# A change to a kernel

A Trainium2 kernel in raw Bass. Each change is traced through the code before it is run; then its result is given, and at the end why.

## The inputs

From the reference program:

~~~python
D_MODEL = 1024
BATCH = 1
SEQ = 256
DEPTH = 2
CTX_LEN = 256
GRID_W = 64
HEAD_DIM = 64
A_Q_HEADS = 6
A_KV_HEADS = 2
F_GROUPS = 4
F_GROUP_CH = 64
C_Q_HEADS = 6
C_KV_HEADS = 2
WINDOW = 128
Q_BLOCK = 128
ROPE_THETA = 10000.0
AXIS_ROT = HEAD_DIM // 2
D_FF = -(-8 * D_MODEL // (3 * 256)) * 256
NORM_EPS = 1e-6
NEG_INF = -1e30
Q_A_W = A_Q_HEADS * HEAD_DIM
KV_A_W = A_KV_HEADS * HEAD_DIM
F_W = F_GROUPS * F_GROUP_CH
Q_C_W = C_Q_HEADS * HEAD_DIM
KV_C_W = C_KV_HEADS * HEAD_DIM
IN_WIDTH = Q_A_W + 2 * KV_A_W + F_W + Q_C_W + 2 * KV_C_W
MIX_WIDTH = Q_A_W + F_W + Q_C_W
NEG_INF_2 = -1e30
FORCE_SCORE = 1e6
DA_HEADS = 4
DA_HEAD_DIM = 64
DA_V_DIM = 2 * DA_HEAD_DIM
SSM_HEADS = 8
SSM_HEAD_DIM = 64
SSM_D_INNER = SSM_HEADS * SSM_HEAD_DIM
SSM_GROUPS = 2
SSM_STATE = 128
SSM_CONV = 4
SSM_CHUNK = 256
SSM_CONV_CH = SSM_D_INNER + 2 * SSM_GROUPS * SSM_STATE
NSA_HEADS = 8
NSA_KV_GROUPS = 2
NSA_HEAD_DIM = 64
NSA_CMP_BLOCK = 32
NSA_CMP_STRIDE = 16
NSA_SEL_BLOCK = 64
def setup_inputs(seed=0):
    out = dict(first_inputs(seed))
    for name, value in second_inputs(seed + 1).items():
        if name != "x":
            out[name + "_2"] = value
    return out
def setup_inputs(seed=0):
    import zlib
    import numpy as np
    out = dict(_drawn_inputs(seed))
    spreads = {}
    factors = {'g_mix': 2.932,
     'q_norm': 2.96,
     'k_norm': 3.81,
     'sink': 64.0,
     'nsa_q_gain_2': 4.528,
     'nsa_k_gain_2': 5.41,
     'mla_cq_gain_2': 3.252,
     'mla_qn_gain_2': 3.255,
     'mla_qr_gain_2': 3.277,
     'mla_kn_gain_2': 3.705,
     'mla_kr_gain_2': 4.889}
    for name, (base, spread) in spreads.items():
        noise = np.random.default_rng([zlib.crc32(name.encode()), seed]).standard_normal(out[name].shape)
        drawn = base * np.exp(spread * noise) if base else spread * noise
        out[name] = jnp.asarray(drawn.astype(out[name].dtype))
    for name, factor in factors.items():
        out[name] = (out[name] * factor).astype(out[name].dtype)
    return out
~~~

## The kernel

This version passes the check below. Parts that the changes do not touch are left out, as marked.

~~~python
import math
import numpy as np
import concourse.bass as bass
from concourse import mybir
F32 = mybir.dt.float32
F32R = mybir.dt.float32r
U32 = mybir.dt.uint32
ALU = mybir.AluOpType
ACT = mybir.ActivationFunctionType
AX_X = mybir.AxisListType.X
P = 128
T = 256
NT = T // P
D = 1024
KT = D // P
# ... lines 16 to 23 left out
PIECE = KT * P
PC = 256
A_COLS = 1536
O_COLS = 1752
# ... lines 28 to 31 left out
    at, where = 0, {}
# ... lines 33 to 51 left out
        self.sem, self.base = nc.alloc_semaphore(name), 0
    def __call__(self, n):
        return self.sem, self.base + n
    def passed(self, n):
        self.base += n
# ... lines 57 to 66 left out
class Program:
    def __init__(self, nc, ap):
        self.nc, self.ap = nc, ap
        def sb(name, *shape):
            return nc.alloc_sbuf_tensor(name, [P, *shape], F32)
# ... lines 72 to 81 left out
        self.projc = sb("projc", NT, A_COLS)
# ... lines 83 to 95 left out
        self.wH = nc.alloc_sbuf_tensor("w_hi", [P, 3, PIECE], F32R)
        self.wL = nc.alloc_sbuf_tensor("w_lo", [P, 3, PIECE], F32R)
        work_at = nc.sbuf_base
        self.work = sb("work", 3072)
        self.srcL2 = nc.alloc_sbuf_tensor_at("src_lo2", [P, KT, T], F32R, offset=work_at + 4 * 1024)
        gates_at = nc.sbuf_base
        self.gates = sb("gates", 2, D)
        self.xnH = nc.alloc_sbuf_tensor_at("xn_hi", [P, NT, D], F32R, offset=gates_at)
        self.cols = sb("cols", N_COLS)
# ... lines 105 to 110 left out
        self.wide = self.rows[:, N_ROWS1:N_ROWS1 + KT * 32].rearrange("p (k j) -> p k j", k=KT)
# ... lines 112 to 121 left out
        self.side = sb("side", KT, NE)
# ... lines 123 to 126 left out
        self.psum = nc.alloc_psum_tensor("bank", [P, 8, 512], F32)
        self.ps = [self.psum[:, i, :] for i in range(8)]
# ... lines 129 to 133 left out
        self.w_lo = [Signal(nc, f"w_lo{i}") for i in range(3)]
        self.w_used = [Signal(nc, f"w_used{i}") for i in range(3)]
# ... lines 136 to 140 left out
    def sig(self, name):
        if name not in self.names:
            self.names[name] = Signal(self.nc, name)
        return self.names[name]
# ... lines 145 to 170 left out
    def load_stream(self, sp, riders=()):
        s = self.streams[self.stream_at]
        g0, c0 = self.used, self.preloaded
# ... lines 174 to 200 left out
def keep_warm(p, pe, bank, n):
    for i in range(n):
        pe.matmul(bank[:, 0:P], p.ident[:, :], p.ident[:, :], start=i == 0, stop=i == n - 1)
# ... lines 204 to 231 left out
def rider_product(p, pe, n):
    ready, kept, turned, added = rider_signals(p)
    pe.wait_ge(p.rider_loaded[n % 2].sem, 16 * (n // 2 + 1))
    if n >= 2:
        pe.wait_ge(added.sem, n - 1)
    w = p.rider[n % 2].rearrange("p (k n) -> p k n", k=KT)
    for k in range(KT):
        j = 32 * (k % 4)
        mm = pe.matmul(p.ps[6 + n % 2][j:j + 32, 0:PC], p.wide[:, k, :], w[:, k, :], start=k < 4, stop=k >= 4)
    mm.then_inc(ready.sem, 1)
def rider_keep(p, dve, n):
    ready, kept, turned, added = rider_signals(p)
    dve.wait_ge(ready.sem, n + 1)
    dve.tensor_copy(p.part[:, n % 2, :], p.ps[6 + n % 2][:, 0:PC]).then_inc(kept.sem, 1)
def rider_turn(p, pe, n):
    ready, kept, turned, added = rider_signals(p)
    pe.wait_ge(kept.sem, n + 1)
    for i in range(2):
        mm = pe.matmul(p.ps[6 + n % 2][:, PC + 2 * i:PC + 2 * i + 2], p.part[:, n % 2, i * P:i * P + P], p.sums,
                       start=True, stop=True)
    mm.then_inc(turned.sem, 1)
def rider_add(p, dve, n):
    ready, kept, turned, added = rider_signals(p)
# ... lines 255 to 277 left out
def spread_act(p, act, gates):
    for hf in range(2):
        act.wait_ge(*p.sig("gate_rows")(hf + 1))
        act.activation(gates[:, hf * 512:hf * 512 + 512], p.ps[6 + hf][:, :],
                       ACT.Copy).then_inc(p.sig("gate_spread").sem, 1)
# ... lines 283 to 286 left out
def adaln(p, loads, ahead):
# ... lines 288 to 292 left out
    ready, kept_v, kept_a = p.sig("ada_chunk_ready"), p.sig("ada_kept_dve"), p.sig("ada_kept_act")
# ... lines 294 to 298 left out
    with nc.Block(no_gpsimd_drain=True) as block:
# ... lines 300 to 303 left out
        def _(act):
            act.activation(p.small[:, 16:32], cT, ACT.Exp, scale=-1.0).then_inc(silu_e.sem, 1)
            start_loads(p, act, loads)
            for c in range(1, n, 2):
                act.wait_ge(*ready(c + 1))
                act.activation(part[:, c * PC:c * PC + PC], p.ps[c % 4][:, 0:PC], ACT.Copy).then_inc(kept_a.sem, 1)
# ... lines 310 to 315 left out
        def _(pe):
# ... lines 317 to 322 left out
            for c in range(n):
# ... lines 324 to 332 left out
                mm.then_inc(ready.sem, 1)
                pe.wait_ge(*ready(c + 1))
# ... lines 335 to 341 left out
        def _(dve):
# ... lines 343 to 350 left out
            for c in range(0, n, 2):
                dve.wait_ge(*ready(c + 1))
                dve.tensor_copy(part[:, c * PC:c * PC + PC], p.ps[c % 4][:, 0:PC]).then_inc(kept_v.sem, 1)
# ... lines 354 to 376 left out
def norm_rows(p, chain, eng, src, gains, junk, on_pool=False):
    parts, tiles, heads, n = src.shape
    first = 224 if on_pool else 0
    st = p.small[:, first:first + tiles * heads]
# ... lines 381 to 399 left out
def rope_rows(chain, eng, src, cos, sin, tmp):
# ... lines 401 to 403 left out
    def wide(t):
# ... lines 405 to 411 left out
def rope(chain, dve, src, cos, sin, tmp):
# ... lines 413 to 416 left out
    def wide(t, k):
# ... lines 418 to 427 left out
        self.order, self.ready = tuple(range(KT)), tuple(range(1, KT + 1))
        self.stats = 0 if ahead else 2 if final is not None else 1
class Ahead:
    def __init__(self, rows, at, loads=0, wait=1, late=False):
        self.rows, self.at, self.loads, self.wait, self.late = rows, at, loads, wait, late
    def root(self, p, pool):
        rsqrts(p, pool, [NT], first=36)
    def step(self, p, chain, dve, c):
        st = p.small[:, 36:36 + NT]
        if c == self.at:
# ... lines 438 to 443 left out
            dve.tensor_scalar(st, st, 1.0 / D, EPS, ALU.mult, ALU.add).then_inc(p.meansq.sem, 1)
# ... lines 445 to 453 left out
        self.order = tuple(ks) + (() if mix is None else (3, 4))
        counts = [j + 1 for j, (sources, _) in enumerate(groups) for _ in range(len(sources) // NT)]
        self.ready = tuple(counts) + (() if mix is None else (len(groups) + 1, len(groups) + 2))
# ... lines 457 to 461 left out
def normed_dve(p, dve, f, split):
    normed, squared, turned, kept_v, kept_a, hi, lo, final = front_signals(p)
    chain = Chain(dve, p.sig("dve_chain"))
    st, h = p.small[:, 0:NT], h_tiles(p)
    def root(n):
        chain(dve.tensor_tensor_reduce(out=p.work[:, 0:D], in0=f.rows[:, 0, :], in1=f.rows[:, 0, :], scale=1.0,
                                       scalar=0.0, op0=ALU.mult, op1=ALU.add, accum_out=st[:, 0:1]))
        dve.wait_ge(*squared(n))
        dve.tensor_scalar(st, st, 1.0 / D, EPS, ALU.mult, ALU.add).then_inc(p.meansq.sem, 1)
# ... lines 471 to 565 left out
def turned_act(p, act, f, split, loads=()):
# ... lines 567 to 569 left out
    for j in range(len(f.groups)):
        act.wait_ge(*turned(j + 1))
        bank, high, low = turned_tiles(p, f, j)
        act.activation(high, bank, ACT.Copy).then_inc(hi.sem, 1)
# ... lines 574 to 579 left out
def turned_dve(p, dve, f, split):
# ... lines 581 to 587 left out
    for j in range(len(f.groups)):
        dve.wait_ge(*hi(j + 1))
        bank, high, low = turned_tiles(p, f, j)
        dve.tensor_tensor(low, bank, high.bitcast(F32), ALU.subtract).then_inc(lo.sem, 1)
# ... lines 592 to 634 left out
def turn(p, groups):
    turned, kept_v, kept_a = p.sig("group_turned"), p.sig("group_kept_dve"), p.sig("group_kept_act")
    n = len(groups)
    with p.nc.Block(no_gpsimd_drain=True) as block:
# ... lines 639 to 648 left out
        def _(dve):
            for j in range(0, n, 2):
                sources, dst = groups[j]
                dve.wait_ge(*turned(j + 1))
                dve.tensor_copy(dst, p.ps[j % 4][0:sources[0].shape[1], 0:dst.shape[1]]).then_inc(kept_v.sem, 1)
# ... lines 654 to 663 left out
def products(pe, out, pairs, start, stop):
    n = len(pairs)
    for i, ((ah, al), (bh, bl)) in enumerate(pairs):
        pe.matmul(out, ah, bh, start=start and i == 0, stop=False, skip_group_check=True)
        pe.matmul(out, ah, bl, start=False, stop=False, skip_group_check=True)
        mm = pe.matmul(out, al, bh, start=False, stop=stop and i == n - 1, skip_group_check=True)
    return mm
def split_side_hi(p, act):
    act.activation(p.sideH[:], p.side[:], ACT.Copy).then_inc(p.sig("side_hi").sem, 1)
def split_side_lo(p, dve):
    dve.wait_ge(*p.sig("side_hi")(1))
    dve.tensor_tensor(p.sideL[:], p.side[:], p.sideH[:].bitcast(F32), ALU.subtract).then_inc(p.sig("side_lo").sem, 1)
def side_product(p, pe, bank):
    mm = products(pe, bank[0:NE, 0:T],
                  [((p.sideH[:, k, :], p.sideL[:, k, :]), (p.srcH[:, k, :], p.srcL[:, k, :])) for k in range(KT)],
                  True, True)
    mm.then_inc(p.sig("side_ready").sem, 1)
def side_keep(p, dve, bank):
    dve.wait_ge(*p.sig("side_ready")(1))
    dve.tensor_copy(p.work[0:NE, 2560:2560 + T], bank[0:NE, 0:T]).then_inc(p.sig("side_kept").sem, 1)
def side_turn(p, pe, bank):
    pe.wait_ge(*p.sig("side_kept")(1))
    for t in range(NT):
        mm = pe.transpose(bank[:, t * NE:t * NE + NE], p.work[0:NE, 2560 + t * P:2560 + t * P + P], p.ident[0:NE, 0:NE])
    mm.then_inc(p.sig("side_turned").sem, 1)
def side_passed(p):
    for name in ("side_ready", "side_kept", "side_turned"):
        p.sig(name).passed(1)
def linear(p, front, n_tok, n_feat=0, out=None, out_feat=None, residual=None, gate=None, side=None,
           out_at=None, loads=(), front_loads=(), beside=None, split=False,
           riders=(), after=None, inline=None, tail=0, ahead=None):
    nc = p.nc
# ... lines 696 to 701 stand in the diff
    front_begins(p, front)
    pairs_of_banks = 3 if riders or gate is not None or side is not None else 4
    at = {}
    for m, r in riders:
        at.setdefault(m, []).append(r)
    diag = p.work[:, 1024:2048]
    with nc.Block(no_gpsimd_drain=True) as block:
# ... lines 709 to 712 left out
        def _(pool):
            if is_norm:
                rsqrts(p, pool, [NT] * front.stats)
            if ahead is not None and not ahead.late:
                ahead.root(p, pool)
            if beside is not None:
                beside(pool, taken)
# ... lines 720 to 722 left out
        def _(act):
            def high(q):
                g, b = g0 + q // 2, q % 3
                if q % 2 == 0:
                    p.wait_chunk(act, g)
                if q >= 3:
                    act.wait_ge(*p.w_used[b](q // 3))
                act.activation(p.wH[:, b, :], p.ring[:, g % RING, (q % 2) * PIECE:(q % 2 + 1) * PIECE],
                               ACT.Copy).then_inc(p.w_hi[b].sem, 1)
            (normed_act if is_norm else turned_act)(p, act, front, high, front_loads)
# ... lines 733 to 739 stand in the diff
                high(q)
            end_loads(p, act, tuple(front_loads) + tuple(loads))
# ... lines 742 to 796 stand in the diff
            def low(q):
                g, b = g0 + q // 2, q % 3
                dve.wait_ge(*p.w_hi[b](q // 3 + 1))
                ins = dve.tensor_tensor(p.wL[:, b, :], p.ring[:, g % RING, (q % 2) * PIECE:(q % 2 + 1) * PIECE],
                                        p.wH[:, b, :].bitcast(F32), ALU.subtract)
                ins.then_inc(p.w_lo[b].sem, 1)
                if q % 2:
                    dve.wait_ge(*p.w_lo[b](q // 3 + 1))
                    dve.sem_inc(p.slot_free.sem, 1)
            if gate is not None:
                spread_dve(p, dve, gate, diag)
            (normed_dve if is_norm else turned_dve)(p, dve, front, low)
            for q in range(2, min(4, 2 * n)):
                low(q)
            for c in range(n):
# ... lines 812 to 835 stand in the diff
                    rider_add(p, dve, r)
                for r in at.get(c, ()):
                    rider_keep(p, dve, r)
                if c == split_at and split:
                    split_side_lo(p, dve)
                if side is not None and c == n - 3:
                    side_keep(p, dve, p.ps[6])
                if inline is not None:
                    inline(dve, chain, c)
                if ahead is not None:
                    ahead.step(p, chain, dve, c)
            if after is not None:
                after(chain, dve)
# ... lines 849 to 856 stand in the diff
    if gate is not None:
        spread_passed(p)
    if split:
        p.sig("side_hi").passed(1)
        sided.passed(1)
    for b in range(3):
        k = len(range(b, 2 * n, 3))
        for s in (p.w_hi[b], p.w_lo[b], p.w_used[b]):
# ... lines 865 to 867 left out
def ffn(p, front, residual, gate=None, loads=(), riders=(), after=None, ahead=None):
    nc = p.nc
    n, g0 = FC, p.used
    GATE, UP, DOWN = 0, 1, 2
    th_ready, z_ready, a_ready = p.sig("ffn_tanh"), p.sig("ffn_z"), p.sig("ffn_a_ready")
    act_hi, act_ready, out_ready = p.sig("ffn_act_hi"), p.sig("ffn_act_ready"), p.sig("ffn_out_ready")
    th = p.work[:, 0:512].rearrange("p (b t) -> p b t", b=2)
    zz = p.work[:, 512:1024].rearrange("p (b t) -> p b t", b=2)
    aT = p.work[:, 1024:1536].rearrange("p (b t) -> p b t", b=2)
    diag = p.work[:, 2048:3072]
    at = {}
    for m, r in riders:
        at.setdefault(m, []).append(r)
    src_ready = p.sig("src_ready")
# ... lines 882 to 884 left out
    def bank(c, kind):
# ... lines 886 to 888 left out
    with nc.Block(no_gpsimd_drain=True) as block:
# ... lines 890 to 898 left out
        def _(act):
            def hi(c, kind):
                if c:
                    act.wait_ge(*p.w_used[kind](c))
                act.activation(p.wH[:, kind, :], piece(c, kind), ACT.Copy).then_inc(p.w_hi[kind].sem, 1)
            def hi_last():
                act.wait_ge(*p.w_used[GATE](n))
                act.activation(p.wH[:, GATE, :], piece(n - 1, DOWN), ACT.Copy).then_inc(p.w_hi[DOWN].sem, 1)
# ... lines 907 to 909 left out
            for c in range(1, n + 1):
# ... lines 911 to 915 left out
                act.wait_ge(*p.w_used[UP](c))
                if c >= 3:
                    act.wait_ge(*z_ready(c - 2))
                act.activation(th[:, (c - 1) % 2, :], bank(c - 1, GATE), ACT.Tanh, scale=0.5).then_inc(th_ready.sem, 1)
# ... lines 920 to 928 left out
        def _(pe):
            normed_pe(p, pe, front)
            for c in range(n + 1):
                if c < n:
                    if c >= 2:
                        pe.wait_ge(*a_ready(c - 1))
                    for kind in (GATE, UP):
                        w = [v[:, kind, :].rearrange("p (k f) -> p k f", k=KT) for v in (p.wH, p.wL)]
                        pe.wait_ge(*p.w_lo[kind](c + 1))
                        for k in range(KT):
                            if c == 0 and kind == GATE:
                                pe.wait_ge(*src_ready(k + 1))
# ... lines 941 to 943 left out
                        mm.then_inc(p.w_used[kind].sem, 1)
                if c:
                    pe.wait_ge(*act_ready(c))
                    down = DOWN if c < n else GATE
                    pe.wait_ge(*p.w_lo[DOWN](c))
# ... lines 949 to 955 left out
                    if c < n:
                        mm.then_inc(p.w_used[DOWN].sem, 1)
                if c == 1 and gate is not None:
                    spread_pe(p, pe, diag)
                if c == 2 and gate is not None:
                    pe.wait_ge(*p.sig("gate_spread")(2))
# ... lines 962 to 968 left out
        def _(dve):
            def lo(c, kind):
                dve.wait_ge(*p.w_hi[kind](c + 1))
                dve.tensor_tensor(p.wL[:, kind, :], piece(c, kind), p.wH[:, kind, :].bitcast(F32),
                                  ALU.subtract).then_inc(p.w_lo[kind].sem, 1)
            def lo_last():
                dve.wait_ge(*p.w_hi[DOWN](n))
                dve.tensor_tensor(p.wL[:, GATE, :], piece(n - 1, DOWN), p.wH[:, GATE, :].bitcast(F32),
                                  ALU.subtract).then_inc(p.w_lo[DOWN].sem, 1)
# ... lines 978 to 981 left out
            for c in range(1, n + 1):
# ... lines 983 to 1000 left out
                dve.wait_ge(*p.w_lo[DOWN](c))
# ... lines 1002 to 1010 left out
            if gate is not None:
                dve.wait_ge(*p.sig("gate_spread")(2))
            for b in range(4):
# ... lines 1014 to 1017 left out
                else:
                    y = p.work[:, (b % 2) * 512:(b % 2) * 512 + 512]
                    cut = slice((b % 2) * 512, (b % 2) * 512 + 512)
# ... lines 1021 to 1037 left out
    S = p.work[:, 0:1024].rearrange("p (b n) -> p b n", b=2)
# ... lines 1039 to 1137 left out
def square_sums(p, chain, dve, src, junk, st):
    parts, tiles, heads, n = src.shape
    sq = junk[:, 0:tiles * heads * n].rearrange("p (t h d) -> p t h d", t=tiles, h=heads)
    chain(dve.tensor_tensor(sq, src, src, ALU.mult))
    chain(dve.tensor_reduce(st.rearrange("p (t h) -> p t h", t=tiles), sq, AX_X, ALU.add))
def mean_squares(p, dve, st, n):
    dve.tensor_scalar(st, st, 1.0 / n, EPS, ALU.mult, ALU.add).then_inc(p.meansq.sem, 1)
def scale_heads(chain, dve, src, st):
    parts, tiles, heads, n = src.shape
    chain(dve.tensor_tensor(src, src, st.rearrange("p (t h) -> p t h", t=tiles).unsqueeze(3)
                            .broadcast_to([parts, tiles, heads, n]), ALU.mult))
def gain_heads(chain, dve, src, gain):
    parts, tiles, heads, n = src.shape
    chain(dve.tensor_tensor(src, src, gain.unsqueeze(1).unsqueeze(1).broadcast_to([parts, tiles, heads, n]), ALU.mult))
def x_heads1(p, proj, l, loads):
    def beside(pool, taken):
# ... lines 1154 to 1160 stand in the diff
    return beside
def x_turns1(p, proj, queries):
    def beside(pool, taken):
        for a in (0, 896):
            rope_rows(pool_chain(p, pool), pool, heads_of(proj, a, 8), p.con_at(CON1, "rope_c", NT),
                      p.con_at(CON1, "rope_s", NT), p.big[:, 0:2048])
            if a == 0:
                rsqrts(p, pool, [16 if queries else 4])
    return beside
# ... lines 1170 to 1176 stand in the diff
            mean_squares(p, dve, st, HD)
        if c == first + 1:
            rsqrt(p, dve, st)
            scale_heads(chain, dve, src, st)
            if queries:
                gain_heads(chain, dve, src[:, :, 0:6, :], p.row(ROWS1, "q_norm", l, HD))
            gain_heads(chain, dve, src[:, :, src.shape[2] - 2:, :], p.row(ROWS1, "k_norm", l, HD))
# ... lines 1184 to 1186 left out
def block1_attention(p, proj, l, x_tokens):
# ... lines 1188 to 1190 left out
    nu = len(units)
# ... lines 1192 to 1194 left out
    E = p.work[:, 0:2048].rearrange("p (b h n) -> p b h n", b=2, h=2)
    PT = [v.rearrange("p (h n) -> p h n", h=2) for v in (p.work[:, 2048:3072], p.big[:, 3584:4608])]
# ... lines 1197 to 1216 left out
        return sum(sink_of(i) is not None for i in range(u))
# ... lines 1218 to 1221 left out
    with p.nc.Block(no_gpsimd_drain=True) as block:
# ... lines 1223 to 1232 left out
        def _(pe):
            def turn_job(j):
                u, kind, i = jobs[j]
                bank = p.ps[6 + u % 2]
# ... lines 1237 to 1294 left out
        def _(act):
            def keep_turned(j):
# ... lines 1297 to 1299 left out
                act.activation(dst, p.ps[6 + u % 2][:, 0:dst.shape[1]], ACT.Copy).then_inc(turn_kept.sem, 1)
# ... lines 1301 to 1368 left out
def block1(p, first_loads, second_loads, last_loads):
# ... lines 1370 to 1378 left out
    for l in range(2):
# ... lines 1380 to 1386 left out
        else:
            linear(p, ctx_src, 3, out=pc, out_at=[256, 512, 1280], beside=x_turns1(p, px, False),
# ... lines 1389 to 1392 left out
        linear(p, block1_mix(px), 4, residual=x, gate=mod(l, 2, 0), riders=riders(12, (0, 0, 2, 2)) if l == 0 else ())
        if l == 0:
            linear(p, block1_mix(pc), 4, residual=ctx, gate=mod(l, 2, 1), riders=riders(16, (0, 0, 2, 2)),
                   ahead=Ahead(x, 1))
        ffn(p, Normed(x, p.scl[:, 1, 0, :], mod(l, 3, 0), banks=(0, 1, 2, 3), ahead=l == 0), x, mod(l, 5, 0),
            loads=() if l == 0 else last_loads, riders=riders(20, range(2, 21, 2)) if l == 0 else (),
            ahead=Ahead(ctx, 4) if l == 0 else None)
        if l == 0:
            ffn(p, Normed(ctx, p.scl[:, 1, 1, :], mod(l, 3, 1), banks=(0, 1, 2, 3), ahead=True), ctx, mod(l, 5, 1),
                riders=riders(30, range(2, 21, 2)), after=norm_scales(p, 1, (0, 1)), ahead=Ahead(x, 4))
def da_heads(p):
# ... lines 1404 to 1410 stand in the diff
    return beside
def diff_attention(p):
    nc = p.nc
    proj, big = p.proj, p.big
    qk = big[:, 0:2048].rearrange("p (h s n) -> p h s n", h=4, s=2)
    E = p.work[:, 0:1536].rearrange("p (b c n) -> p b c n", b=2, c=2)
    PT = p.work[:, 1536:2304].rearrange("p (b n) -> p b n", b=2)
# ... lines 1418 to 1423 left out
    nu = 4
# ... lines 1425 to 1435 left out
    with nc.Block(no_gpsimd_drain=True) as block:
# ... lines 1437 to 1553 left out
        def _(dve):
# ... lines 1555 to 1558 left out
            def maxima(u):
# ... lines 1560 to 1562 left out
                wide = edge.unsqueeze(1).broadcast_to([P, 2, P])
# ... lines 1564 to 1632 left out
def mamba(p):
# ... lines 1634 to 1648 left out
    order = (4, 5, 6, 7, 0, 1, 2, 3)
# ... lines 1650 to 1661 left out
    with nc.Block(no_gpsimd_drain=True) as block:
# ... lines 1663 to 1712 left out
        def _(act):
# ... lines 1714 to 1720 left out
            def tanh(i):
# ... lines 1722 to 1724 left out
                act.activation(th[:, i % 2, :], cv[:, order[i], :], ACT.Tanh).then_inc(tanhed.sem, 1)
# ... lines 1726 to 1754 left out
        def _(dve):
# ... lines 1756 to 1771 left out
            def gate(t):
# ... lines 1773 to 1807 left out
            for t in range(NT):
                dve.wait_ge(*rooted(t + 1))
                for g in range(2):
                    v = y[:, t, g * T:g * T + T]
                    ins = dve.scalar_tensor_tensor(out=v, in0=v, scalar=square[:, 2 * t + g:2 * t + g + 1],
                                                   in1=p.gates[:, 1, g * T:g * T + T], op0=ALU.mult, op1=ALU.mult)
# ... lines 1814 to 1819 left out
def even_layer(p, loads):
    raw = p.projc[:].rearrange("p t c -> p (t c)")[:, 0:KT * T].rearrange("p (k t) -> p k t", k=KT)
    linear(p, Normed(p.x, p.col("ev_mix"), final=p.gates[:, 0, :], warm=28), 8, 4, out=p.proj[:, :, 0:2048], out_feat=raw,
           side=p.proj[:, :, 2048:2056], loads=loads, beside=da_heads(p), split=True)
    diff_attention(p)
    y = mamba(p)
    linear(p, Turned([(cut_rows(p.proj, 0, 2), 0), (cut_rows(p.proj, 2 * P, 2), 2), (cut_rows(y, 0, 2), 4),
                      (cut_rows(y, 2 * P, 2), 6)]), 4, residual=p.x)
    ffn(p, Normed(p.x, p.col("ev_ffn"), banks=(0, 1, 2, 3)), p.x)
# ... lines 1829 to 1848 stand in the diff
        if c in (4, 5):
            for w in (c - 4,):
                scale_heads(chain, dve, keys[w], st[:, 4 * w:4 * w + 4])
                gain_heads(chain, dve, keys[w], p.row(ROWS2, "nsa_k", 1 + w, HD))
                rope_rows(chain, dve, keys[w], p.con_at(CON2, "rope_c", NT), p.con_at(CON2, "rope_s", NT), p.work[:, 512:1024])
    return inline
def nsa(p, w1, w2):
# ... lines 1856 to 1878 left out
    nu = len(units)
# ... lines 1880 to 1904 left out
    def out_rows(m):
        return proj[:, :, m * P:m * P + P].rearrange("p t (h d) -> p h t d", h=2)
    with nc.Block(no_gpsimd_drain=True) as block:
# ... lines 1908 to 1919 left out
        def _(pe):
# ... lines 1921 to 1978 left out
            def compressed_step(u):
                bank = p.ps[7]
# ... lines 1981 to 2068 left out
        def _(dve):
            chain = Chain(dve, p.sig("dve_chain"))
            keys = ck[:, 0, :, :]
# ... lines 2072 to 2107 left out
            def keep(u):
# ... lines 2109 to 2114 left out
                wide = r.unsqueeze(3).broadcast_to([P, 2, NT, HD])
                if w == 0:
                    dve.tensor_tensor(out_rows(m), o[:, :, :, 0:HD], wide, ALU.mult).then_inc(done.sem, 1)
                else:
                    dve.tensor_tensor(tmp, o[:, :, :, 0:HD], wide, ALU.mult).then_inc(done.sem, 1)
                    dve.wait_ge(*done(u + 1))
                    chain(dve.tensor_tensor(out_rows(m), out_rows(m), tmp, ALU.add))
            def compressed_step(u):
                bank = p.ps[7]
# ... lines 2124 to 2177 left out
                if u == 9:
                    for t in range(NT):
                        dve.wait_ge(*c_out(t + 1))
                        o = proj[:, t, 0:512]
                        dve.tensor_tensor(o, o, bank, ALU.add).then_inc(c_taken.sem, 1)
# ... lines 2183 to 2211 left out
    st = p.small[:, 0:6]
# ... lines 2213 to 2216 left out
        ins = dve.tensor_scalar(v, v, 1.0 / n, EPS, ALU.mult, ALU.add)
# ... lines 2218 to 2229 left out
def mla(p, w_uq, w_ukv):
# ... lines 2231 to 2247 left out
    st = p.small[:, 64:88].rearrange("p (t k h) -> p t k h", t=NT, k=3)
# ... lines 2249 to 2273 left out
    with nc.Block(no_gpsimd_drain=True) as block:
# ... lines 2275 to 2436 left out
        def _(dve):
# ... lines 2438 to 2441 left out
            def pair(t, c):
# ... lines 2443 to 2517 left out
def route(p, gain):
# ... lines 2519 to 2522 left out
    at = p.small[:, 32:36].rearrange("p (t c) -> p t c", t=NT)
# ... lines 2524 to 2527 left out
    first = p.small[:, 80:96].rearrange("p (t e) -> p t e", t=NT)
# ... lines 2529 to 2533 left out
    with nc.Block(no_gpsimd_drain=True) as block:
# ... lines 2535 to 2561 left out
        def _(dve):
# ... lines 2563 to 2579 left out
            dve.tensor_tensor(hot, first, second, ALU.add).then_inc(chosen.sem, 1)
# ... lines 2581 to 2608 left out
def moe(p):
    nc = p.nc
    g0 = p.used
    DOWN = 2
    work = p.work
# ... lines 2614 to 2652 left out
    with nc.Block(no_gpsimd_drain=True) as block:
        @block.sync
        def _(sp):
            pairs = sp.value_load(p.trip[0:1, 0:1], min_val=4, max_val=8)
            with sp.Fori(1, pairs * rounds) as rnd:
                for r in range(RING):
                    for half in range(2):
                        sp.wait_ge(p.w_lo[half].sem, rnd * RING + (p.w_lo[half].base + r - 3))
                    p.load_sides(sp, (g0 + r) % RING, (rnd % (4 * rounds)) * RING + r)
                    sp.wait_ge(p.w_lo[DOWN].sem, rnd * RING + (p.w_lo[DOWN].base + r - 5))
# ... lines 2663 to 2667 left out
            for r in range(2):
                sp.wait_ge(p.w_lo[DOWN].sem, pairs * (2 * FC) + (p.w_lo[DOWN].base + r - 5))
                p.load_down(sp, (g0 + r + 2) % RING, NE * FC - 2 + r)
        @block.tensor
        def _(pe):
# ... lines 2673 to 2689 left out
            def up(i, k):
                hs = slice((k // FC % 2) * P, (k // FC % 2) * P + P)
                srcH, srcL = sources[k // FC // 2 % 2]
                for half in range(2):
                    wh, wl = [v[:, half, :].rearrange("p (k n) -> p k n", k=4) for v in sets[k % 2]]
                    pe.wait_ge(*at(p.w_lo[half], i, k + 1))
# ... lines 2696 to 2698 left out
                    mm.then_inc(p.w_used[half].sem, 1)
# ... lines 2700 to 2704 left out
            def down(i, k):
                pe.wait_ge(*at(act_ready, i, k + 1))
                pe.wait_ge(*at(p.w_lo[DOWN], i, k + 1))
                wh, wl = [v[:, DOWN, :] for v in sets[k % 2]]
                ts = slice((k % 2) * P, (k % 2) * P + P)
                for hf in range(2):
                    cut = slice(hf * 512, hf * 512 + 512)
                    mm = products(pe, p.ps[hf][:, :], [((p.actH[:, ts], p.actL[:, ts]), (wh[:, cut], wl[:, cut]))],
                                  k % FC == 0, k % FC == FC - 1)
                mm.then_inc(p.w_used[DOWN].sem, 1)
            def scatter(i, j, q):
# ... lines 2716 to 2721 left out
                cut = slice(hf * 512, hf * 512 + 512)
# ... lines 2723 to 2754 left out
        def _(act):
# ... lines 2756 to 2760 left out
            def keep_output(i, j):
                act.wait_ge(*at(p.w_used[DOWN], i, (j + 1) * FC))
# ... lines 2763 to 2768 left out
            def step(i, b, r, first, last):
                k = b * FC + r
                def hi_side(half):
                    if half == 0:
                        act.wait_ge(*loaded_at(p.slot_loaded, g0, i, k))
                    act.wait_ge(*at(p.w_used[half], i, k - 1))
# ... lines 2775 to 2778 left out
                if there(r, 2, first):
                    act.wait_ge(*at(p.w_used[1], i, m + 1))
# ... lines 2781 to 2784 left out
                if there(r, 3, first):
                    act.wait_ge(*at(a_turned, i, m + 1))
                    act.wait_ge(*at(p.w_used[DOWN], i, m - 1))
# ... lines 2788 to 2793 left out
                if there(r, 2, first):
                    act.wait_ge(*loaded_at(p.dn_loaded, 0, i, m))
                    act.wait_ge(*at(p.w_used[DOWN], i, m - 1))
# ... lines 2797 to 2803 left out
        def _(dve):
# ... lines 2805 to 2824 left out
            def keep_output_rest(i, j):
                for hf in range(2):
                    cut = slice(hf * 512, hf * 512 + 512)
# ... lines 2828 to 2830 left out
            def step(i, b, r, first, last):
                k = b * FC + r
                def lo(m, piece, kind):
                    wh, wl = [v[:, kind, :] for v in sets[m % 2]]
                    dve.wait_ge(*at(p.w_hi[kind], i, m + 1))
                    dve.tensor_tensor(wl, piece, wh.bitcast(F32), ALU.subtract).then_inc(p.w_lo[kind].sem, 1)
# ... lines 2837 to 2841 left out
                bank = p.ps[2 + m % 2]
# ... lines 2843 to 2879 left out
def odd_layer(p):
# ... lines 2881 to 2885 left out
    linear(p, Normed(p.x, p.col("od_mix")), 7, out=p.proj[:, :, 0:O_COLS],
           out_at=[c * PC for c in OD_ORDER], beside=nsa_heads(p), inline=nsa_keys(p), tail=14, loads=[
# ... lines 2888 to 2924 left out
def constants():
# ... lines 2926 to 2944 left out
    pad = lambda m: np.concatenate([m, np.zeros((P - len(m), m.shape[1]))], 0).astype(f)
    valid = end[None] <= q[:, None]
    tri = (q[:, None] <= q[None]).astype(f)
    con1 = np.concatenate([tile(window), tile(dft_seq), dft_cos.astype(f), dft_sin.astype(f), tile(c1), tile(s1)], 1)
    con2 = np.concatenate([tile(np.where(q[None] <= q[:, None], 0.0, NEG)), tile(tri), tile(np.where(tri > 0, 0.0, NEG)),
                           tile(c2), tile(s2), pad(c2[end]), pad(s2[end]), tile(np.where(valid, 0.0, NEG)),
                           tile(valid.astype(f)), np.tile(np.arange(P, dtype=f), (P, 1)),
                           pad(np.concatenate([np.eye(16), ] * 8, 1)[0:N_CMP]),
                           np.repeat(np.eye(8), 16, 0).astype(f)], 1)
    assert con1.shape[1] == N_CON1 and con2.shape[1] == N_CON2
    return con1, con2
def kernel(**inputs):
    import concourse.bacc as bacc
    from concourse.bass_utils import run_bass_kernel_spmd
    a = {k: np.asarray(v) for k, v in inputs.items()}
    arrays = {}
    def feature_columns(v):
        return v.reshape(-1, P).T
    def chunks(w, width):
        n = -(-w.shape[1] // width)
# ... lines 2965 to 2970 stand in the diff
        for i, w in enumerate((gate, up)):
            out[:, :, i].reshape(n, P, KT, P)[:] = w.reshape(KT, P, n, P).transpose(2, 1, 0, 3)
        out[:, :, 2] = down.reshape(n, P, D)
        return out.reshape(n, P, SLOT)
    arrays["x"] = a["x"].reshape(T, D)
    arrays["ctx"] = a["ctx"].reshape(T, D)
    order = [0, 3, 1, 4, 2, 5]
    heads = np.concatenate([np.arange(h * HD, h * HD + HD) for h in order])
    in_cols, out_rows = np.arange(1536), np.arange(1024)
    in_cols[0:384], in_cols[896:1280] = heads, 896 + heads
# ... lines 2981 to 3002 stand in the diff
        sides[:, :, :, :, i] = a[k][0].reshape(NE, KT, P, FC, P).transpose(0, 3, 2, 1, 4)
    moe_w[:, :, :, 0:2 * PIECE] = sides.reshape(NE, FC, P, 2 * PIECE)
    moe_w[:, :, :, 2 * PIECE:] = a["moe_w_down_2"][0].reshape(NE, FC, P, D)
    arrays["moe"] = moe_w.reshape(NE * FC, P, SLOT)
    arrays["od_ffn"] = a["od_norm_ffn_2"].reshape(1, D)
    arrays["router"] = np.ascontiguousarray(a["moe_router_2"][0].reshape(KT, P, NE).transpose(1, 0, 2))
    arrays["cmp_w1"] = np.ascontiguousarray(np.tile(a["nsa_cmp_w1_2"][0].reshape(2, 32, HD, HD).transpose(2, 0, 1, 3),
                                                      (2, 1, 1, 1)))
    arrays["cmp_w2"] = np.ascontiguousarray(np.tile(a["nsa_cmp_w2_2"][0].transpose(1, 0, 2), (2, 1, 1)))
    arrays["w_uq"] = np.ascontiguousarray(a["mla_w_uq_2"][0].reshape(2, P, 768).transpose(1, 0, 2))
    arrays["w_ukv"] = a["mla_w_ukv_2"][0]
    pos = a["nsa_cmp_pos_2"][0].transpose(2, 0, 1).reshape(HD, 64)
    arrays["cols"] = np.concatenate([
# ... lines 3016 to 3018 left out
        np.stack([a["c"][0].reshape(KT, P), a["c_ctx"].reshape(KT, P)], -1).transpose(1, 0, 2).reshape(P, 16),
        a["ssm_conv_w_2"][0].reshape(4, KT, P).transpose(2, 1, 0).reshape(P, 32),
        feature_columns(a["ssm_conv_b_2"][0]), np.concatenate([pos, pos], 0),
# ... lines 3022 to 3043 left out
~~~

## The check

Each version is built for the chip and then run in the instruction-level simulator with its race detector on. The run must end, and the outputs must be finite and agree with the reference within bounds. A version can fail by a data race, a semaphore race, a deadlock, NaN or inf, wrong values, a read of memory that it has not written, or a refusal by the build. The simulator fills memory that was never written with NaN and refuses most reads of bytes that still belong to an earlier tile.

## Change 1, to the kernel above

~~~diff
--- before.py
+++ after.py
@@ -696,6 +696,12 @@
     ready, taken, src_ready = p.sig("chunk_ready"), p.sig("chunk_taken"), p.sig("src_ready")
     n, g0 = n_tok + n_feat, p.used
     out_at = out_at or [c * PC for c in range(n_tok)]
+    wide = n_tok // 2
+    nu = n - wide
+    def unit(c):
+        return c // 2 if c < 2 * wide else c - wide
+    def ends(c):
+        return c >= 2 * wide or c % 2 == 1
     is_norm = isinstance(front, Normed)
     sided = p.sig("side_lo")
     split_at = min(3, n - 1)
@@ -733,7 +739,7 @@
             for q in range(2, 2 * n):
                 if q == 3:
                     start_loads(p, act, loads)
-                if q == 4 and gate is not None:
+                if q == 6 and gate is not None:
                     spread_act(p, act, p.gates[:, 0, :])
                 if q == 2 * split_at and split:
                     split_side_hi(p, act)
@@ -742,55 +748,63 @@
         @block.tensor
         def _(pe):
             (normed_pe if is_norm else turned_pe)(p, pe, front)
-            def product(c, k, m, start, stop):
-                b = (2 * c + k // 4) % 3
-                wh, wl = [v[:, b, :].rearrange("p (k n) -> p k n", k=4)[:, k % 4, :] for v in (p.wH, p.wL)]
+            def product(q, i, m):
+                c, b = q // 2, q % 3
+                per, cols = (2, 2 * PC) if c < 2 * wide else (4, PC)
+                k = front.order[i] if c < n_tok else i
+                wh, wl = [v[:, b, :].rearrange("p (k n) -> p k n", k=per)[:, i % per, :] for v in (p.wH, p.wL)]
                 ms = slice(m * P, m * P + P)
                 if c < n_tok:
                     pair = (p.srcH[:, k, ms], p.srcL[:, k, ms]), (wh, wl)
                 else:
                     pair = (wh[:, ms], wl[:, ms]), (p.srcH[:, k, :], p.srcL[:, k, :])
-                return products(pe, p.ps[2 * (c % pairs_of_banks) + m][:, 0:PC], [pair], start, stop)
-            for i, k in enumerate(front.order):
-                if k // 4 not in [j // 4 for j in front.order[:i]]:
-                    pe.wait_ge(*p.w_lo[k // 4](1))
-                pe.wait_ge(*src_ready(front.ready[i]))
-                for m in range(2):
-                    mm = product(0, k, m, i == 0, i == KT - 1)
-                if k // 4 not in [j // 4 for j in front.order[i + 1:]]:
-                    mm.then_inc(p.w_used[k // 4].sem, 1)
-            pe.wait_ge(*p.w_used[0](1))
-            pe.wait_ge(*p.w_used[1](1))
+                return products(pe, p.ps[2 * (unit(c) % pairs_of_banks) + m][:, 0:cols], [pair], i == 0, i == KT - 1)
+            def first_of(q):
+                c = q // 2
+                return 2 * (q % 4) if c < 2 * wide else 4 * (q % 2)
+            def beside_slot(c):
+                if side is not None and c == n - 3:
+                    pe.wait_ge(*sided(1))
+                    side_product(p, pe, p.ps[6])
+                if side is not None and c == n - 2:
+                    side_turn(p, pe, p.ps[7])
+                for r in at.get(c - 1, ()):
+                    rider_turn(p, pe, r)
+                for r in at.get(c, ()):
+                    rider_product(p, pe, r)
+            for q in range(4):
+                pe.wait_ge(*p.w_lo[q % 3](q // 3 + 1))
+                for i in (2 * q, 2 * q + 1):
+                    pe.wait_ge(*src_ready(front.ready[i]))
+                    for m in range(2):
+                        mm = product(q, i, m)
+                mm.then_inc(p.w_used[q % 3].sem, 1)
+            pe.wait_ge(*p.w_used[0](2))
             pe.sem_inc(ready.sem, 1)
             if gate is not None:
                 spread_pe(p, pe, diag)
-                pe.wait_ge(*p.sig("gate_spread")(2))
-            for r in at.get(0, ()):
-                rider_product(p, pe, r)
-            for q in range(2, 2 * n):
-                c, h, b = q // 2, q % 2, q % 3
+            for q in range(4, 2 * n):
+                c, b, i0 = q // 2, q % 3, first_of(q)
+                per = 2 if c < 2 * wide else 4
                 pe.wait_ge(*p.w_lo[b](q // 3 + 1))
-                if h == 0 and c >= pairs_of_banks:
-                    pe.wait_ge(*taken(c - pairs_of_banks + 1))
+                if i0 == 0 and unit(c) >= pairs_of_banks:
+                    pe.wait_ge(*taken(unit(c) - pairs_of_banks + 1))
                 for m in range(2):
-                    for k in range(4 * h, 4 * h + 4):
-                        mm = product(c, k, m, k == 0, k == KT - 1)
+                    for i in range(i0, i0 + per):
+                        mm = product(q, i, m)
                 mm.then_inc(p.w_used[b].sem, 1)
-                if h:
+                if q % 2 and ends(c):
                     pe.wait_ge(*p.w_used[b](q // 3 + 1))
                     pe.sem_inc(ready.sem, 1)
-                    if side is not None and c == n - 3:
-                        pe.wait_ge(*sided(1))
-                        side_product(p, pe, p.ps[6])
-                    if side is not None and c == n - 2:
-                        side_turn(p, pe, p.ps[7])
-                    for r in at.get(c - 1, ()):
-                        rider_turn(p, pe, r)
-                    for r in at.get(c, ()):
-                        rider_product(p, pe, r)
+                if q == 4 and gate is not None:
+                    pe.wait_ge(*p.sig("gate_spread")(2))
+                if q < 8:
+                    beside_slot(q - 4)
+                elif q % 2:
+                    beside_slot(c)
             if tail:
-                pe.wait_ge(*taken(n - 2))
-                keep_warm(p, pe, p.ps[2 * ((n - 3) % pairs_of_banks)], tail)
+                pe.wait_ge(*taken(nu - 2))
+                keep_warm(p, pe, p.ps[2 * ((nu - 3) % pairs_of_banks)], tail)
         @block.vector
         def _(dve):
             chain = Chain(dve, p.sig("dve_chain"))
@@ -812,24 +826,27 @@
                 for q in (2 * c + 4, 2 * c + 5):
                     if q < 2 * n and q % 2 == 0:
                         low(q)
-                dve.wait_ge(*ready(c + 1))
-                if c == 0 and gate is not None:
-                    dve.wait_ge(*p.sig("gate_spread")(2))
-                for m in range(2):
-                    bank = p.ps[2 * (c % pairs_of_banks) + m][:, 0:PC]
-                    cut = slice(c * PC, c * PC + PC)
-                    if c >= n_tok:
-                        ins = dve.tensor_copy(out_feat[:, 2 * (c - n_tok) + m, :], bank)
-                    elif residual is None:
-                        w = min(PC, out.shape[2] - out_at[c])
-                        ins = dve.tensor_copy(out[:, m, out_at[c]:out_at[c] + w], bank[:, 0:w])
-                    elif gate is None:
-                        ins = dve.tensor_tensor(residual[:, m, cut], residual[:, m, cut], bank, ALU.add)
-                    else:
-                        y = p.work[:, m * PC:m * PC + PC]
-                        chain(dve.tensor_tensor(y, bank, p.gates[:, 0, cut], ALU.mult))
-                        ins = dve.tensor_tensor(residual[:, m, cut], residual[:, m, cut], y, ALU.add)
-                ins.then_inc(taken.sem, 1)
+                if ends(c):
+                    u = unit(c)
+                    c0, cols = (c - 1, 2 * PC) if c < 2 * wide else (c, PC)
+                    dve.wait_ge(*ready(u + 1))
+                    if u == 0 and gate is not None:
+                        dve.wait_ge(*p.sig("gate_spread")(2))
+                    for m in range(2):
+                        bank = p.ps[2 * (u % pairs_of_banks) + m][:, 0:cols]
+                        cut = slice(c0 * PC, c0 * PC + cols)
+                        if c >= n_tok:
+                            ins = dve.tensor_copy(out_feat[:, 2 * (c - n_tok) + m, :], bank)
+                        elif residual is None:
+                            w = min(cols, out.shape[2] - out_at[c0])
+                            ins = dve.tensor_copy(out[:, m, out_at[c0]:out_at[c0] + w], bank[:, 0:w])
+                        elif gate is None:
+                            ins = dve.tensor_tensor(residual[:, m, cut], residual[:, m, cut], bank, ALU.add)
+                        else:
+                            y = p.work[:, m * cols:m * cols + cols]
+                            chain(dve.tensor_tensor(y, bank, p.gates[:, 0, cut], ALU.mult))
+                            ins = dve.tensor_tensor(residual[:, m, cut], residual[:, m, cut], y, ALU.add)
+                    ins.then_inc(taken.sem, 1)
                 if 2 * c + 5 < 2 * n:
                     low(2 * c + 5)
                 for r in at.get(c - 1, ()):
@@ -849,8 +866,8 @@
             if side is not None:
                 dve.wait_ge(*p.sig("side_turned")(1))
                 dve.tensor_copy(side, p.ps[7][:, 0:NT * NE].rearrange("p (m n) -> p m n", m=NT))
-    ready.passed(n)
-    taken.passed(n)
+    ready.passed(nu)
+    taken.passed(nu)
     if side is not None:
         side_passed(p)
     front_passed(p, front)
@@ -1154,7 +1171,7 @@
         chain, junk = pool_chain(p, pool), p.big[:, 0:2048]
         if loads:
             pool.wait_ge(*p.sig("small_loaded")(16 * len(loads)))
-        pool.wait_ge(*taken(2))
+        pool.wait_ge(*taken(1))
         src = heads_of(proj, 0, 8)
         norm_rows(p, chain, pool, src, [(0, 6, p.row(ROWS1, "q_norm", l, HD)), (6, 2, p.row(ROWS1, "k_norm", l, HD))],
                   junk, True)
@@ -1170,7 +1187,7 @@
 def ctx_heads1(p, proj, l, queries):
     src = heads_of(proj, 0, 8) if queries else heads_of(proj, 6 * HD, 2)
     st = p.small[:, 0:16 if queries else 4]
-    first = 1 if queries else 0
+    first = 1
     def inline(dve, chain, c):
         if c == first:
             square_sums(p, chain, dve, src, p.work[:, 0:1024], st)
@@ -1404,7 +1421,7 @@
     def beside(pool, taken):
         chain, junk = pool_chain(p, pool), p.big[:, 0:2048]
         for i, name in enumerate(("da_q", "da_k")):
-            pool.wait_ge(*taken(2 * i + 2))
+            pool.wait_ge(*taken(i + 1))
             v = heads_of(p.proj, 512 * i, 8)
             norm_rows(p, chain, pool, v, [(0, 8, p.row(ROWS2, name))], junk, True)
             rope_rows(chain, pool, v, p.con_at(CON2, "rope_c", NT), p.con_at(CON2, "rope_s", NT), junk)
@@ -1829,20 +1846,20 @@
 def nsa_heads(p):
     def beside(pool, taken):
         chain, junk = pool_chain(p, pool), p.big[:, 0:2048]
-        pool.wait_ge(*taken(2))
+        pool.wait_ge(*taken(1))
         v = heads_of(p.proj, 0, 8)
         norm_rows(p, chain, pool, v, [(0, 8, p.row(ROWS2, "nsa_q"))], junk, True)
         rsqrts(p, pool, [8])
         rope_rows(chain, pool, v, p.con_at(CON2, "rope_c", NT), p.con_at(CON2, "rope_s", NT), junk)
     return beside
-OD_ORDER = (0, 1, 3, 4, 2, 5, 6)
+OD_ORDER = (0, 1, 3, 4, 5, 6, 2)
 def nsa_keys(p):
     keys = [heads_of(p.proj, 768 + 256 * w, 2) for w in range(2)]
     st = p.small[:, 0:8]
     def inline(dve, chain, c):
-        if c in (2, 3):
-            square_sums(p, chain, dve, keys[c - 2], p.work[:, 0:256], st[:, 4 * (c - 2):4 * (c - 2) + 4])
         if c == 3:
+            for w in range(2):
+                square_sums(p, chain, dve, keys[w], p.work[:, 0:256], st[:, 4 * w:4 * w + 4])
             mean_squares(p, dve, st, HD)
         if c == 4:
             rsqrt(p, dve, st)
@@ -2965,6 +2982,11 @@
         if n * width != w.shape[1]:
             w = np.concatenate([w, np.zeros((w.shape[0], n * width - w.shape[1]), w.dtype)], 1)
         return np.ascontiguousarray(w.reshape(KT, P, n, width).transpose(2, 1, 0, 3).reshape(n, P, KT * width))
+    def wide_chunks(w, n_tok=None, order=range(KT)):
+        c = chunks(w, PC).reshape(-1, P, KT, PC)
+        n = 2 * ((len(c) if n_tok is None else n_tok) // 2)
+        w = c[0:n, :, list(order)].reshape(n // 2, 2, P, 2, 4, PC).transpose(0, 3, 2, 4, 1, 5)
+        return np.concatenate([w.reshape(n, P, KT * PC), c[n:].reshape(-1, P, KT * PC)])
     def ffn_chunks(gate, up, down):
         n = gate.shape[-1] // P
         out = np.empty((n, P, 3, KT * P), gate.dtype)
@@ -2981,22 +3003,23 @@
     out_rows[0:384], out_rows[640:1024] = heads, 640 + heads
     for l in range(2):
         arrays[f"w_ada{l}"] = chunks(a["w_ada"][l], PC)
-        arrays[f"w_in{l}"] = chunks(a["w_in"][l][:, in_cols], PC)
-        arrays[f"w_out{l}"] = chunks(a["w_out"][l][out_rows], PC)
+        arrays[f"w_in{l}"] = wide_chunks(a["w_in"][l][:, in_cols])
+        arrays[f"w_out{l}"] = wide_chunks(a["w_out"][l][out_rows], order=(0, 1, 2, 5, 6, 7, 3, 4))
         arrays[f"ffn{l}"] = ffn_chunks(a["w_gate"][l], a["w_up"][l], a["w_down"][l])
-    arrays["w_in1_kv"] = arrays["w_in1"][[1, 2, 5]]
+    arrays["w_in1_kv"] = wide_chunks(a["w_in"][1][:, in_cols].reshape(D, 6, PC)[:, [1, 2, 5]].reshape(D, 3 * PC))
     ev = a["ev_w_in_2"][0]
-    arrays["ev_in"] = chunks(ev[:, 0:3072], PC)
+    arrays["ev_in"] = wide_chunks(ev[:, 0:3072], 8)
     arrays["w_dt"] = np.ascontiguousarray(ev[:, 3072:3080].reshape(KT, P, 8).transpose(1, 0, 2))
-    arrays["ev_out"] = chunks(a["ev_w_out_2"][0], PC)
+    arrays["ev_out"] = wide_chunks(a["ev_w_out_2"][0])
     arrays["ffn_ev"] = ffn_chunks(a["ffn_w_gate_2"][0], a["ffn_w_up_2"][0], a["ffn_w_down_2"][0])
     nsa_order = np.array([0, 4, 1, 5, 2, 6, 3, 7])
     nsa_heads_at = (nsa_order[:, None] * HD + np.arange(HD)[None]).reshape(-1)
     od_cols, od_rows = np.arange(O_COLS), np.arange(D)
     od_cols[0:512], od_rows[0:512] = nsa_heads_at, nsa_heads_at
     od_cols[1280:1304] = 1280 + (nsa_order[:, None] * 3 + np.arange(3)[None]).reshape(-1)
-    arrays["od_in"] = np.ascontiguousarray(chunks(a["od_w_in_2"][0][:, od_cols], PC)[list(OD_ORDER)])
-    arrays["od_out"] = chunks(a["od_w_out_2"][0][od_rows], PC)
+    arrays["od_in"] = wide_chunks(np.pad(a["od_w_in_2"][0][:, od_cols], ((0, 0), (0, 7 * PC - O_COLS)))
+                                  .reshape(D, 7, PC)[:, list(OD_ORDER)].reshape(D, 7 * PC))
+    arrays["od_out"] = wide_chunks(a["od_w_out_2"][0][od_rows])
     moe_w = np.empty((NE, FC, P, SLOT), np.float32)
     sides = moe_w[:, :, :, 0:2 * PIECE].reshape(NE, FC, P, KT, 2, P)
     for i, k in enumerate(("moe_w_gate_2", "moe_w_up_2")):
~~~

### Trace

1. The diff, hunk by hunk.
 - `linear` head: `wide = n_tok // 2`, `nu = n - wide`, `unit(c)`, `ends(c)`. Token chunks pair into 512-column units.
 - Scalar engine: `spread_act` moves from q == 4 to q == 6 (banks 6 and 7, `gate_rows`, `gate_spread`).
 - Tensor engine: `product(q, i, m)` on `wH`/`wL`, banks `2 * (unit % pairs) + m`; the first four pieces are walked with `src_ready`; later pieces, `ready`, `taken` and rider slots are renumbered.
 - Vector engine: the bank is taken only where `ends(c)`, up to 512 columns; `y` spans `work` 0:1024.
 - `ready.passed(nu)`, `taken.passed(nu)`.
 - Pool waits: `taken(1)` in `x_heads1` and `nsa_heads`, `taken(i + 1)` in `da_heads`.
 - `ctx_heads1`: `first = 1` for both forms.
 - `OD_ORDER` and `nsa_keys`: new order, both keys squared at c == 3.
 - Host: `wide_chunks` for w_in, w_out, w_in1_kv, ev_in, ev_out, od_in and od_out.

2. Does the host layout match `product`? `wide_chunks` reshapes to (n/2, 2, P, 2, 4, PC) and transposes with (0, 3, 2, 4, 1, 5). Each stored chunk is therefore half the k's, 4 k by 512 columns, and one 1024-float piece is 2 k by 512. `product` views k=2 and takes `i % 2`, with i = 2 * (q % 4) and the next. q = 0..3 gives i = 0..7. The source index is `front.order[i]`, and the host permutes only w_out, to (0, 1, 2, 5, 6, 7, 3, 4). The printed `self.order` ends in (3, 4) when a mix exists, which agrees; the construction of `ks` is left out. Single chunks stay in natural order and view k=4. The 512-column fp32 output fills exactly one 2 KiB bank, legal by the Trainium skill's page on PSUM.

3. Can the gate path lock? n = 4, wide = 2. Scalar issues high(4) and high(5), needing q = 1 and q = 2 consumed, then `spread_act`. Tensor runs q = 0..3, `spread_pe`, then q = 4, which needs low(4). Vector issues low(4) in iteration 0 and its high(4) precedes the spread. Tensor then waits `gate_spread(2)` before the first rider touches bank 6. Vector low(6) needs high(6), which follows the spread and `w_used[0](2)`, from q = 3. No cycle.

4. Do riders still meet? Slots 0, 1, 2, 3 sit after q = 4, 5, 6, 7. The turn in slot 1 needs the keep of Vector iteration 0, which follows low(5), whose buffer was released by q = 2. The product in slot 2 needs the adds of iteration 1, after low(7), whose buffer was released by q = 4. For n = 6, slot 4 after q = 9 needs iteration 3 and low(11), released by q = 8. All are satisfied. n = 3 reaches only slots 0 and 1; its call's riders, if any, are in left-out lines.

5. Are banks reused too early? With three pairs, unit 3 begins at q = 12 and waits `taken(1)`. For n_tok = 8, n = 12, c = 9 is unit 5 and `ready(6)` is its sixth increment. The side product at slot 9 uses bank 6, outside the three pairs. `side_turn` at slot 10 waits on the keep in iteration 9, preceded by low(23), released by q = 20; q = 20 is issued before that slot. This closes.

6. Does `y` collide with `diag`? `y` is 0:512 and 512:1024; `diag` starts at 1024. `cut` is c0 * 256 onward, 0:512 and 512:1024. The write of `y` is followed by `chain`. No overlap there.

7. Are the pool waits wide enough? `taken(1)` now covers columns 0:512, all 8 heads of 64. `da_k` at 512 waits `taken(2)`, unit 1, columns 512:1024. Both cover their reads.

8. Odd layer: n_tok = 7, wide = 3, nu = 4. Units land at 0:512, 768:1280, 1280:1752 (w = min(512, 472)) and 512:768. The keys at 768 and 1024 are taken in iteration 3. Is the same-engine read after that copy ordered? Between them comes `low(2 * c + 5)` = low(11), and 11 < 14. Since 11 is odd it executes `dve.wait_ge(*p.w_lo[b](q // 3 + 1))`, a wait on a Vector instruction later than the copies. ScalarE/VectorE queues are strict FIFO by the PSUM page, so that wait stands behind the copies. The tail waits `taken(2)` and warms bank 2, unit 1's. This closes, and shows that the inline read depends on the odd `low`.

9. The same question for `ctx_heads1`, now with `first = 1`. With queries, n = 6: iteration 1 has low(7), 7 < 12, with its wait. Ordered.
 Without queries, the printed call is `linear(p, ctx_src, 3, out=pc, out_at=[256, 512, 1280], ...)`, so n = 3 and wide = 1. Iteration 0: low(4), `ends(0)` false, low(5). Iteration 1: q = 6, 7 fail `q < 2 * n`; `ends(1)` true; `ready(1)`; two `tensor_copy` into `out[:, m, 256:768]`, the second with `then_inc(taken.sem, 1)`. Next `if 2 * c + 5 < 2 * n` is 7 < 6, false. No low, hence no wait. Riders, split and side give no visible wait in this iteration.
 Then `inline(dve, chain, 1)` runs `square_sums`, whose first instruction is `chain(dve.tensor_tensor(sq, src, src, ALU.mult))` with `src = heads_of(proj, 6 * HD, 2)`, columns 384:512 of both tiles. Those bytes were just written by the copies.

10. Could `chain` or the queue order it? The instruction is already issued when passed to `chain`, so any wait there follows the read; it cannot stand before it. The Trainium skill's VectorE page says the DRAIN does not make a same-engine read-after-write safe, and shows the tail of a just-written tile read stale without a semaphore. The m = 1 copy directly precedes the multiply. Elsewhere the code waits on `done(u + 1)` before reading its own Vector write, the same discipline.

11. Was it ordered before? Formerly `first = 0`: the copy of chunk 0 to 256:512 was followed by low(5), 5 < 6, odd, with its wait, then the squares. The change moves the read to an iteration with no such wait. The call's `inline=` argument lies in left-out lines. The `queries` false form, its 4 statistics in `small[:, 0:4]`, and `rsqrts(p, pool, [16 if queries else 4])` under `x_turns1(p, px, False)` match this call.

12. Weighing. Layout, banks, gates, riders and odd-layer keys close on the printed lines. The remaining fault is the unordered Vector write of `pc` columns 384:512 and the Vector read in `square_sums` for the three-chunk context projection. It is present on every schedule, since no semaphore stands between the two. No cycle or miscount comes before it. The forecast is that the race detector reports this pair as a data race.

Verdict before the run: it fails with a data race (chance of passing: 12 in 100).

### Result

The version failed with a data race.

~~~text
RaceCondition: Single-core race (core 0)
READ(projc) without proper synchronization with prior op WRITE(projc) which is DVE instruction #740, but this READ is only synchronized with DVE instructions through #739.
Prior Instruction I-8595 : DVE TensorCopy wait:S[chunk_ready]>=14 out=[dt.float32@projc_set+256:[[3072, 128], [1, 512]]] in=[dt.float32@bank_set:[[4096, 128], [1, 512]]] 
Current Instruction I-8597 : DVE TensorTensor out=[dt.float32@work_set:[[3072, 128], [1, 256]]] in=[dt.float32@projc_set+384:[[3072, 128], [1536, 2], [1, 128]], dt.float32@projc_set+384:[[3072, 128], [1536, 2], [1, 128]]] op=AluOpType.mult  update:S[dve_chain]++1
~~~

## Trying a fix

Steps 9 to 11 found this fault. The prior I-8595 is the m = 0 `tensor_copy` of unit 0, DVE #740, writing `projc` 256:768; I-8597 is the `square_sums` multiply reading from 384, synchronized only through #739. A wait on `chunk_taken` must stand before that read; the keys in `nsa_keys` keep their `low(11)` wait.

~~~diff
--- before.py
+++ after.py
@@ -1191,4 +1191,5 @@
     def inline(dve, chain, c):
         if c == first:
+            dve.wait_ge(*p.sig("chunk_taken")(1))
             square_sums(p, chain, dve, src, p.work[:, 0:1024], st)
             mean_squares(p, dve, st, HD)
~~~

The m = 1 copy of unit 0 raises `chunk_taken` and follows the m = 0 copy on the Vector queue, so the wait for base + 1 covers both copies before the multiply. The base moves only in `taken.passed(nu)` after the block, and both increments come from Vector, so no cycle or miscount arises. The risk is a second fault in a later call, such as the order behind `od_out` or the left-out end of `ctx_heads1`. Chance of passing: 85 in 100.

The patched version passed the check.

The run confirms that a wait on `chunk_taken` before `square_sums` removes the reported race; the patched version was not run on a chip. The patch cures the fault and keeps the whole change. With queries the wait is redundant, since low(7) already waits after the copies. A wait could stand in `linear` before `inline` instead, for the number of units taken so far, which would serve every inline reader. With its fixed count of 1 it would lock there at c == 0 in every call with a wide unit, because Vector raises `taken` first at c == 1. No run tested the odd-layer hunk alone.

## Why change 1 failed

The deciding rule is on the Trainium skill's VectorE page, and the race detector enforces it: a same-engine read after write, with no explicit drain between the two, needs a semaphore. Before the change, the wait inside low(5) protected these lines.

Harm on a chip is not settled. The stale reads measured there were a written tile's last ≈32 bf16 columns, or a `[P,1]` scalar. This read ends at column 512, with 256 columns written after it, and was not run.

The trace in hindsight. The forecast of the trace was right. Step 9 decided it, and step 11 correctly found the wait that was lost. The message bears out step 10's claim about `chain`, whose definition is left out, and confirms the call's `inline=`, which step 11 inferred. The message names the tile 0 copy, while step 10 stressed the tile 1 copy; both stand unordered before the read. Step 2 rested on the left-out construction of `ks`. The patched version passes with the printed layout, bank and rider logic unaltered, so no second fault is shown in the simulator.

To carry over. When a change regroups a loop and moves a Vector read into the trip that writes its input, find the wait between the write and the read in the shortest call too, since a wait lent by an unrelated guarded step, such as `low(2 * c + 5)`, may be absent there.
